# A change to a kernel

A Trainium2 kernel in Tile. Each change is traced through the code before it is run; then its result is given, and at the end why.

## The inputs

From the reference program:

~~~python
D_MODEL = 1024
BATCH = 1
SEQ = 256
DEPTH = 1
HEAD_DIM = 64
CONV_WIDTH = D_MODEL // 4
RET_WIDTH = D_MODEL // 4
ATT_WIDTH = D_MODEL // 2
MIX_WIDTH = CONV_WIDTH + RET_WIDTH + ATT_WIDTH
RET_HEADS = RET_WIDTH // HEAD_DIM
ATT_HEADS = ATT_WIDTH // HEAD_DIM
CONV_K = 31
RET_CHUNK = 128
MOBA_BLOCK = 256
MOBA_TOPK = 3
Q_CHUNK = 32
RMS_EPS = 1e-6
LN_EPS = 1e-5
NEG = -1e30
IN_SIZES = (CONV_WIDTH, CONV_WIDTH, CONV_WIDTH,
            RET_WIDTH, RET_WIDTH, RET_WIDTH, RET_WIDTH,
            ATT_WIDTH, ATT_WIDTH, ATT_WIDTH, ATT_WIDTH)
IN_WIDTH = sum(IN_SIZES)
SPLIT_POINTS = tuple(int(s) for s in np.cumsum(IN_SIZES)[:-1])
kernel_name = "hymba_conv_retention_moba_hybrid"
_drawn_inputs = setup_inputs
def setup_inputs(seed: int = 0) -> dict:
    key = jax.random.key(seed)
    ks = jax.random.split(key, 12)
    f32 = jnp.float32
    x = jax.random.normal(ks[0], (BATCH, SEQ, D_MODEL), f32)
    norm_g = 1.0 + 0.05 * jax.random.normal(ks[1], (DEPTH, D_MODEL), f32)
    w_in = jax.random.normal(ks[2], (DEPTH, D_MODEL, IN_WIDTH), f32) * D_MODEL ** -0.5
    conv_w = jax.random.normal(ks[3], (DEPTH, CONV_K, CONV_WIDTH), f32) * CONV_K ** -0.5
    conv_b = 0.02 * jax.random.normal(ks[4], (DEPTH, CONV_WIDTH), f32)
    conv_ln_g = 1.0 + 0.05 * jax.random.normal(ks[5], (DEPTH, CONV_WIDTH), f32)
    conv_ln_b = 0.02 * jax.random.normal(ks[6], (DEPTH, CONV_WIDTH), f32)
    conv_pw_w = jax.random.normal(ks[7], (DEPTH, CONV_WIDTH, CONV_WIDTH), f32) * CONV_WIDTH ** -0.5
    conv_pw_b = 0.02 * jax.random.normal(ks[8], (DEPTH, CONV_WIDTH), f32)
    w_out = jax.random.normal(ks[9], (DEPTH, MIX_WIDTH, D_MODEL), f32) * MIX_WIDTH ** -0.5
    final_g = 1.0 + 0.05 * jax.random.normal(ks[10], (D_MODEL,), f32)
    return {"x": x, "norm_g": norm_g, "w_in": w_in, "conv_w": conv_w, "conv_b": conv_b,
            "conv_ln_g": conv_ln_g, "conv_ln_b": conv_ln_b, "conv_pw_w": conv_pw_w,
            "conv_pw_b": conv_pw_b, "w_out": w_out, "final_g": final_g}
def setup_inputs(seed=0):
    import zlib
    import numpy as np
    out = dict(_drawn_inputs(seed))
    spreads = {}
    factors = {'conv_b': 8.0, 'conv_ln_g': 5.448, 'conv_ln_b': 8.0, 'conv_pw_b': 8.0}
    for name, (base, spread) in spreads.items():
        noise = np.random.default_rng([zlib.crc32(name.encode()), seed]).standard_normal(out[name].shape)
        drawn = base * np.exp(spread * noise) if base else spread * noise
        out[name] = __import__('jax').numpy.asarray(drawn.astype(out[name].dtype))
    for name, factor in factors.items():
        out[name] = (out[name] * factor).astype(out[name].dtype)
    return out
~~~

## The kernel

This version passes the check below.

~~~python
from contextlib import ExitStack
import numpy as np
import concourse.bass as bass
import concourse.tile as tile
from concourse import mybir
from concourse.masks import make_identity
from concourse._compat import with_exitstack
F32 = mybir.dt.float32
BF16 = mybir.dt.bfloat16
F32R = mybir.dt.float32r
AF = mybir.ActivationFunctionType
ALU = mybir.AluOpType
PSUM = bass.MemoryType.PSUM
P = 128
SEQ = 256
D = 1024
KC = D // P
HD = 64
TAPS = 31
RET_HEADS = 4
ATT_HEADS = 8
GW = 512
WARM = 8
RAW, PARTS = 7, 8
SPLIT_AHEAD, LOAD_AHEAD = 4, 6
ON_DVE = set(range(10))
FILL = {1: 4, 2: 5, 3: 3, 4: 4, 5: 4, 6: 4, 7: 4, 8: 4, 9: 5, 10: 4, 11: 4, 12: 4, 13: 4, 14: 4, 15: 5}
A_VAL, A_GLU, A_GATE, R_Q, R_K, R_V, R_GATE, M_Q, M_K, M_V, M_GATE = (
    0, 256, 512, 768, 1024, 1280, 1536, 1792, 2304, 2816, 3328)
ROW_GROUP = [(M_V, 512), (R_V, 256), (R_GATE, 256)]
SLOTS = [A_VAL, A_GLU, A_VAL + P, A_GLU + P, A_GATE, A_GATE + P,
         M_GATE, M_GATE + P, M_GATE + 2 * P, M_GATE + 3 * P, R_Q, R_K, R_Q + P, R_K + P,
         M_Q, M_K, M_Q + P, M_K + P, M_Q + 2 * P, M_K + 2 * P, M_Q + 3 * P, M_K + 3 * P]
NS = len(SLOTS)
POINT = 21
CH = 32
@with_exitstack
def hybrid(ctx: ExitStack, tc: tile.TileContext, xt, xn, wi, wo, taps, pw, fg, dec, dist, out):
    nc = tc.nc
    const = ctx.enter_context(tc.tile_pool(name="const", bufs=1))
    rawp = ctx.enter_context(tc.tile_pool(name="rawp", bufs=RAW))
    hlp = ctx.enter_context(tc.tile_pool(name="hlp", bufs=PARTS))
    work = ctx.enter_context(tc.tile_pool(name="work", bufs=2))
    psum = ctx.enter_context(tc.tile_pool(name="psum", bufs=7, space=PSUM))
    accp = ctx.enter_context(tc.tile_pool(name="accp", bufs=1, space=PSUM))
    ctx.enter_context(tc.manual_schedule())
    def bank(name):
        return psum.tile([P, 512], F32, name=name, tag="ps")
    w_of = lambda n: nc.const_aps.tensor(1.0, [P, n], BF16)
    p_warm = bank("p_warm")
    for _ in range(WARM):
        nc.tensor.matmul(p_warm, w_of(P), w_of(512), start=True, stop=True)
    tiny = const.tile([P, 2], F32, name="tiny")
    nc.gpsimd.memset(tiny, 0.0)
    nc.scalar.activation(tiny[:, 1:2], tiny[:, 0:1], AF.Silu)
    mhalf = const.tile([P, 8], F32, name="mhalf")
    nc.gpsimd.memset(mhalf, -0.5)
    ident = const.tile([P, P], F32, name="ident")
    make_identity(nc, ident)
    u = const.tile([P, 2, TAPS - 1 + SEQ], F32, name="u")
    nc.gpsimd.memset(u[:, :, :TAPS - 1], 0.0)
    units = []
    for k in range(KC):
        for i in range(2 if k < 2 else 1):
            n = GW if k < 2 else 2 * GW
            units.append((wi, k * 2 * GW + i * GW, n, f"g{k}_{i}"))
    ROWS = len(units)
    at_slot = {}
    for n in range(NS):
        if n == POINT:
            PW = len(units)
            units.append((pw, 0, 512, "pw"))
        at_slot[n] = len(units)
        units.append((wi, 2 * KC * GW + n * KC * P, KC * P, f"s{n}"))
    WO = len(units)
    units += [(wo, h * KC * GW + 2 * i * GW, 2 * GW, f"o{h}_{i}") for i in range(4) for h in range(2)]
    raws, parts = {}, {}
    def load(j):
        src, off, n, name = units[j]
        raws[j] = rawp.tile([P, 1024], F32, name="raw_" + name, tag="raw")[:, :n]
        nc.sync.dma_start(out=raws[j], in_=src[:, off:off + n])
    def high(j):
        n, name = units[j][2:]
        hi = hlp.tile([P, 1024], F32R, name="hi_" + name, tag="hi")[:, :n]
        lo = hlp.tile([P, 1024], F32R, name="lo_" + name, tag="lo")[:, :n]
        nc.scalar.copy(out=hi, in_=raws[j])
        parts[j] = hi, lo
    def low(j):
        hi, lo = parts[j]
        eng = nc.vector if j in ON_DVE else nc.gpsimd
        eng.tensor_tensor(out=lo, in0=raws.pop(j), in1=hi.bitcast(F32), op=ALU.subtract)
    at = {"load": 0, "split": 0}
    def ahead(j):
        while at["load"] < min(len(units), j + LOAD_AHEAD + 1) or at["split"] < min(len(units), j + SPLIT_AHEAD + 1):
            if at["split"] < min(at["load"], j + SPLIT_AHEAD + 1) and at["load"] - at["split"] >= RAW - 1 or \
                    at["load"] >= min(len(units), j + LOAD_AHEAD + 1):
                high(at["split"])
                low(at["split"])
                at["split"] += 1
            else:
                load(at["load"])
                extra.get(at["load"], lambda: None)()
                at["load"] += 1
    xt_sb = const.tile([P, CH + KC * SEQ], F32, name="xt_sb", tag="xt_dec")
    xh = const.tile([P, KC, SEQ], F32R, name="xh")
    xl = const.tile([P, KC, SEQ], F32R, name="xl")
    xn_sb = const.tile([P, 2, D], F32, name="xn_sb")
    ch = const.tile([P, CH], F32, name="ch")
    cb = [ch[:, 8 + c:9 + c] for c in range(2)]
    lng = [ch[:, 10 + c:11 + c] for c in range(2)]
    lnb = [ch[:, 12 + c:13 + c] for c in range(2)]
    pwb = [ch[:, 14 + c:15 + c] for c in range(2)]
    tp = const.tile([P, 2, TAPS], F32, name="tp")
    dec_sb = const.tile([P, RET_HEADS, 384], F32, name="dec_sb", tag="xt_dec")
    dist_sb = const.tile([P, 384], F32, name="dist_sb")
    fg_sb = const.tile([P, D], F32, name="fg_sb")
    def load_x(k):
        a, b = (0 if k == 0 else CH + k * SEQ), CH + (k + 1) * SEQ
        nc.sync.dma_start(out=xt_sb[:, a:b], in_=xt[:, a:b])
    def load_fg():
        nc.sync.dma_start(out=fg_sb, in_=bass.AP(tensor=fg.tensor, offset=fg.offset, ap=[[0, P], [1, D]]))
    extra = {ROWS + 2: lambda: nc.sync.dma_start(out=tp, in_=taps),
             ROWS + 8: lambda: nc.sync.dma_start(out=dec_sb, in_=dec),
             ROWS + 10: lambda: nc.sync.dma_start(out=dist_sb, in_=dist),
             WO + 7: load_fg}
    def x_chunk(k):
        src, g = xt_sb[:, CH + k * SEQ:CH + (k + 1) * SEQ], xt_sb[:, k:k + 1]
        if k == 0:
            nc.vector.tensor_scalar(xh[:, k], src, g, None, op0=ALU.mult)
        else:
            nc.scalar.activation(xh[:, k], src, AF.Copy, scale=g)
        nc.vector.scalar_tensor_tensor(xl[:, k], src, g, xh[:, k].bitcast(F32), op0=ALU.mult, op1=ALU.subtract)
    def rsqrt(dst, src, n, mul, add):
        t = work.tile([P, 8], F32, name="rs_t", tag="rs_t")[:, :n]
        nc.vector.tensor_scalar(t, src, mul, add, op0=ALU.mult, op1=ALU.add)
        nc.gpsimd.tensor_tensor(out=dst, in0=t, in1=mhalf[:, :n], op=ALU.pow)
    ss = const.tile([P, 2], F32, name="ss")
    rstd = const.tile([P, 2], F32, name="rstd")
    rb_sb = const.tile([P, SEQ], F32, name="rb_sb")
    def square(b):
        junk = work.tile([P, D], BF16, name="junk", tag="junk", bufs=1)
        nc.scalar.activation(junk, xn_sb[:, b], AF.Square, accum_out=ss[:, b:b + 1])
    def mm3(p, lh, ll, rh, rl, first, last):
        nc.tensor.matmul(p, lh, rh, start=first, stop=False)
        nc.tensor.matmul(p, ll, rh, start=False, stop=False)
        return nc.tensor.matmul(p, lh, rl, start=False, stop=last)
    pv = [bank(f"p_rows{b}") for b in range(4)]
    def rows(k, pieces):
        for w, part in ((0, 0), (0, 1), (1, 0)):
            for i, hi, lo in pieces:
                for b in range(2):
                    s = slice(b * P, (b + 1) * P)
                    nc.tensor.matmul(pv[2 * i + b], (xl if part else xh)[:, k, s], lo if w else hi,
                                     start=(k == 0 and w == 0 and part == 0), stop=(k == KC - 1 and w == 1))
    j = 0
    load_x(0)
    for k in range(KC):
        mine = [j, j + 1] if k < 2 else [j]
        for m in mine:
            load(m)
        if k < KC - 1:
            load_x(k + 1)
        if k in (3, 5):
            nc.sync.dma_start(out=xn_sb[:, k // 4], in_=xn[:, k // 4])
        high(mine[0])
        x_chunk(k)
        low(mine[0])
        for m in mine[1:]:
            high(m)
            low(m)
        if k in (5, 6):
            square(k - 5)
        if k == 6:
            rsqrt(rstd, ss, 2, 1.0 / D, 1e-6)
        if k < 2:
            for i, m in enumerate(mine):
                rows(k, [(i, *parts.pop(m))])
        else:
            hi, lo = parts.pop(j)
            rows(k, [(i, hi[:, i * GW:(i + 1) * GW], lo[:, i * GW:(i + 1) * GW]) for i in range(2)])
        j += len(mine)
    nc.vector.tensor_copy(out=ch, in_=xt_sb[:, :CH])
    at["load"] = at["split"] = ROWS
    ahead(ROWS - 1)
    rb = bank("p_rb")
    for b in range(2):
        nc.tensor.matmul(rb[:, b * P:(b + 1) * P], rstd[:, b:b + 1].to_broadcast([P, P]), ident, start=True, stop=True)
    nc.scalar.copy(out=rb_sb, in_=rb[:, :SEQ])
    mv = const.tile([P, 2, 512], F32, name="mv")
    rv = const.tile([P, 2, 256], F32, name="rv")
    rgate = const.tile([P, 2, 256], F32, name="rgate")
    for b in range(2):
        nc.scalar.activation(mv[:, b], pv[b], AF.Copy, scale=rstd[:, b:b + 1])
    for b in range(2):
        nc.scalar.activation(rgate[:, b], pv[2 + b][:, 256:], AF.Silu, scale=rstd[:, b:b + 1])
        nc.scalar.activation(rv[:, b], pv[2 + b][:, :256], AF.Copy, scale=rstd[:, b:b + 1])
    def cols(n, between):
        hi, lo = parts.pop(at_slot[n])
        p = bank(f"p_s{n}")[:, :SEQ]
        for k in range(KC):
            s = slice(k * P, (k + 1) * P)
            nc.tensor.matmul(p, hi[:, s], xh[:, k], start=(k == 0), stop=False)
            nc.tensor.matmul(p, hi[:, s], xl[:, k], start=False, stop=False)
        for f in between:
            f()
        for k in range(KC):
            s = slice(k * P, (k + 1) * P)
            nc.tensor.matmul(p, lo[:, s], xh[:, k], start=False, stop=(k == KC - 1))
        return p
    def scaled(dst, p):
        nc.vector.tensor_tensor(out=dst, in0=p, in1=rb_sb, op=ALU.mult)
    yh = const.tile([P, KC, SEQ], F32R, name="yh")
    yl = const.tile([P, KC, SEQ], F32R, name="yl")
    def put_y(c, src):
        nc.scalar.copy(out=yh[:, c], in_=src)
        nc.vector.tensor_tensor(out=yl[:, c], in0=src, in1=yh[:, c].bitcast(F32), op=ALU.subtract)
    gates = const.tile([P, 6, SEQ], F32, name="gates")
    sh = const.tile([P, 2, SEQ], F32R, name="sh")
    sll = const.tile([P, 2, SEQ], F32R, name="sll")
    acc = const.tile([P, 2, SEQ], F32, name="acc")
    sums = accp.tile([P, 2, SEQ], F32, name="sums")
    todo = []
    def glu(c, val, gl):
        sg = work.tile([P, SEQ], F32, name="sg", tag="sg", bufs=1)
        scaled(sg, gl)
        nc.scalar.activation(sg, sg, AF.Sigmoid)
        scaled(val, val)
        nc.vector.tensor_tensor(out=u[:, c, TAPS - 1:], in0=val, in1=sg, op=ALU.mult)
        todo.extend((c, t) for t in range(TAPS))
    def fill(n):
        for c, t in todo[:n]:
            w = tp[:, c, t:t + 1]
            if t == 0:
                nc.vector.tensor_scalar(sums[:, c], u[:, c, :SEQ], w, cb[c], op0=ALU.mult, op1=ALU.add)
            else:
                to = acc if t == TAPS - 1 else sums
                nc.vector.scalar_tensor_tensor(to[:, c], u[:, c, t:t + SEQ], w, sums[:, c],
                                               op0=ALU.mult, op1=ALU.add)
        del todo[:n]
    yn = const.tile([P, 2, 256], F32, name="yn", tag="yn_ro")
    def conv_norm():
        for b in range(2):
            p = bank(f"p_ln{b}")
            for c in range(2):
                nc.tensor.transpose(p[:, c * P:(c + 1) * P], acc[:, c, b * P:(b + 1) * P], ident)
            s6 = work.tile([P, 6], F32, name="ln_s", tag="ln_s")
            mvv = work.tile([P, 2], F32, name="ln_mv", tag="ln_mv")
            rs = work.tile([P, 1], F32, name="ln_r", tag="ln_r")
            nc.vector.bn_stats(out=s6, in_=p[:, :256])
            nc.vector.bn_aggr(out=mvv, in_=s6)
            rsqrt(rs, mvv[:, 1:2], 1, 1.0, 1e-5)
            norms.append((b, p, mvv, rs))
    norms = []
    def conv_back():
        for b, p, mvv, rs in norms:
            nc.vector.tensor_scalar(yn[:, b], p[:, :256], mvv[:, 0:1], rs, op0=ALU.subtract, op1=ALU.mult)
        for c in range(2):
            p = bank(f"p_z{c}")[:, :SEQ]
            for b in range(2):
                nc.tensor.transpose(p[:, b * P:(b + 1) * P], yn[:, b, c * P:(c + 1) * P], ident)
            nc.scalar.activation(sh[:, c], p, AF.Silu, bias=lnb[c], scale=lng[c])
            nc.scalar.activation(p, p, AF.Silu, bias=lnb[c], scale=lng[c])
            nc.vector.tensor_tensor(out=sll[:, c], in0=p, in1=sh[:, c].bitcast(F32), op=ALU.subtract)
    def conv_point():
        pwh, pwl = parts.pop(PW)
        for c in range(2):
            p = bank(f"p_pw{c}")[:, :SEQ]
            for k in range(2):
                s = slice(k * 256 + c * P, k * 256 + (c + 1) * P)
                mm3(p, pwh[:, s], pwl[:, s], sh[:, k], sll[:, k], k == 0, k == 1)
            nc.vector.scalar_tensor_tensor(p, p, pwb[c], gates[:, 4 + c], op0=ALU.add, op1=ALU.mult)
            put_y(c, p)
    rq, rk, st = {}, {}, {}
    def heads(p, name):
        t = work.tile([P, SEQ], F32, name=name, tag=name)
        scaled(t, p)
        return t
    def ret_scores(c):
        ps = [bank(f"p_st{2 * c + a}") for a in range(2)]
        for lhs, rhs, o, n in ((slice(0, P), slice(0, SEQ), 0, 256), (slice(P, SEQ), slice(P, SEQ), 256, P)):
            for a in range(2):
                r = slice(HD * a, HD * (a + 1))
                nc.tensor.matmul(ps[a][:, o:o + n], rk[c][r, lhs], rq[c][r, rhs], start=True, stop=True)
        for a in range(2):
            h = 2 * c + a
            st[h] = work.tile([P, 384], F32, name=f"st{h}", tag="st", bufs=4)
            nc.vector.tensor_tensor(out=st[h], in0=ps[a][:, :384], in1=dec_sb[:, h], op=ALU.mult)
    yr = const.tile([P, 2, 256], F32, name="yr")
    ro = {}
    def ret_values():
        ro[0] = const.tile([P, 2, SEQ], F32, name="ro", tag="yn_ro")
        for c in range(2):
            p = bank(f"p_rot{c}")
            for part in range(2):
                for h in (2 * c, 2 * c + 1):
                    r = slice(HD * (h % 2), HD * (h % 2) + HD)
                    hs = slice(h * HD, (h + 1) * HD)
                    if part == 0:
                        nc.tensor.matmul(p[r, :SEQ], rv[:, 0, hs], st[h][:, :SEQ], start=True, stop=False)
                    else:
                        nc.tensor.matmul(p[r, P:SEQ], rv[:, 1, hs], st[h][:, SEQ:], start=False, stop=True)
            nc.scalar.copy(out=ro[0][:, c], in_=p[:, :SEQ])
    rets = []
    def ret_norm():
        for b in range(2):
            p = bank(f"p_ro{b}")
            for c in range(2):
                nc.tensor.transpose(p[:, c * P:(c + 1) * P], ro[0][:, c, b * P:(b + 1) * P], ident)
            mv_ = work.tile([P, RET_HEADS, 2], F32, name="gn_mv", tag="gn_mv")
            for h in range(RET_HEADS):
                hs = slice(h * HD, (h + 1) * HD)
                s6 = work.tile([P, 6], F32, name="gn_s", tag="gn_s", bufs=4)
                nc.vector.bn_stats(out=s6, in_=p[:, hs])
                nc.vector.bn_aggr(out=mv_[:, h], in_=s6)
            rs = work.tile([P, RET_HEADS], F32, name="gn_r", tag="gn_r")
            rsqrt(rs, mv_[:, :, 1], RET_HEADS, 1.0, 1e-5)
            g3 = rgate[:, b].rearrange("p (h d) -> p h d", d=HD)
            nc.gpsimd.tensor_tensor(out=g3, in0=g3, in1=rs[:, :, None].to_broadcast([P, RET_HEADS, HD]), op=ALU.mult)
            p3 = p[:, :256].rearrange("p (h d) -> p h d", d=HD)
            nc.vector.tensor_tensor(out=p3, in0=p3, in1=mv_[:, :, 0:1].to_broadcast([P, RET_HEADS, HD]),
                                    op=ALU.subtract)
            rets.append(p)
    def ret_back():
        for b, p in enumerate(rets):
            nc.vector.tensor_tensor(out=yr[:, b], in0=p[:, :256], in1=rgate[:, b], op=ALU.mult)
        for c in range(2):
            p = bank(f"p_yr{c}")[:, :SEQ]
            for b in range(2):
                nc.tensor.transpose(p[:, b * P:(b + 1) * P], yr[:, b, c * P:(c + 1) * P], ident)
            put_y(2 + c, p)
    mq, mk, pt, pr, sms, bias = {}, {}, {}, {}, {}, {}
    def alibi(hp):
        for h in (2 * hp, 2 * hp + 1):
            bias[h] = work.tile([P, 384], F32, name=f"bias{h}", tag="bias", bufs=2)
            nc.scalar.mul(bias[h], dist_sb, -8.0 * 2.0 ** (-8.0 * (h + 1) / ATT_HEADS))
    def scores(hp):
        ps = [bank(f"p_sc{hp}{a}") for a in range(2)]
        for lhs, n, o in ((slice(P, 256), 256, 0), (slice(0, P), P, 256)):
            for a in range(2):
                r = slice(HD * a, HD * (a + 1))
                nc.tensor.matmul(ps[a][:, o:o + n], mq[hp][r, lhs], mk[hp][r, :n], start=True, stop=True)
        for a in range(2):
            h = 2 * hp + a
            lg = work.tile([P, 384], F32, name="lg", tag="lg")
            pr[h] = work.tile([P, 384], F32, name="pr", tag="pr", bufs=3)
            mn = work.tile([P, 2], F32, name="mn", tag="mn")
            sms[h] = work.tile([P, 2], F32, name="sm", tag="sm")
            for i, s in enumerate((slice(0, 256), slice(256, 384))):
                nc.vector.tensor_tensor_reduce(lg[:, s], ps[a][:, s], bias[h][:, s], -0.125, 3.0e38,
                                               ALU.add, ALU.min, mn[:, i:i + 1])
                nc.scalar.activation(pr[h][:, s], lg[:, s], AF.Exp, bias=mn[:, i:i + 1], scale=-1.0,
                                     accum_out=sms[h][:, i:i + 1])
    def soft(hp):
        for h in (2 * hp, 2 * hp + 1):
            ri = work.tile([P, 2], F32, name="ri", tag="ri")
            nc.vector.reciprocal(ri, sms[h])
            for i, s in enumerate((slice(0, 256), slice(256, 384))):
                nc.scalar.activation(pr[h][:, s], pr[h][:, s], AF.Copy, scale=ri[:, i:i + 1])
    def turn(hp):
        for a in range(2):
            h = 2 * hp + a
            p = bank(f"p_pt{h}")
            for o, s in ((0, 256), (P, 0), (256, P)):
                nc.tensor.transpose(p[:, o:o + P], pr[h][:, s:s + P], ident)
            pt[h] = work.tile([P, 384], F32, name="pt", tag="pt", bufs=2)
            (nc.scalar.copy if a else nc.vector.tensor_copy)(out=pt[h], in_=p[:, :384])
    def values(hp):
        p = bank(f"p_o{hp}")
        for part in range(2):
            for a in range(2):
                h = 2 * hp + a
                hs = slice(h * HD, (h + 1) * HD)
                r = slice(HD * a, HD * (a + 1))
                if part == 0:
                    nc.tensor.matmul(p[r, :256], mv[:, 0, hs], pt[h][:, :256], start=True, stop=False)
                else:
                    nc.tensor.matmul(p[r, P:256], mv[:, 1, hs], pt[h][:, 256:384], start=False, stop=True)
        p = p[:, :SEQ]
        nc.vector.tensor_tensor(out=p, in0=p, in1=gates[:, hp], op=ALU.mult)
        put_y(4 + hp, p)
    first, mid, then = {}, {}, {}
    def plan(table, n, f, *args):
        table.setdefault(n, []).append(lambda: f(*args))
    plan(mid, 12, ret_scores, 0)
    plan(mid, 14, ret_scores, 1)
    plan(mid, 16, ret_values)
    plan(mid, 17, ret_norm)
    plan(mid, 20, ret_back)
    plan(mid, 18, conv_norm)
    plan(mid, 20, conv_back)
    plan(then, POINT, conv_point)
    for hp in range(4):
        n = 16 + 2 * hp
        plan(first, n - 1, alibi, hp)
        plan(mid, n, scores, hp)
        plan(first, n + 1, soft, hp)
        plan(mid, n + 1, turn, hp)
        plan(mid, n + 2, values, hp)
    got = {}
    for n in range(NS):
        ahead(at_slot[n])
        for f in first.get(n, ()):
            f()
        p = got[n] = cols(n, mid.get(n, ()))
        if n < 4:
            if n % 2:
                glu(n // 2, got[n - 1], p)
        elif n < 10:
            g = gates[:, n if n < 6 else n - 6]
            scaled(g, p)
            nc.scalar.activation(g, g, AF.Silu)
        else:
            m = (n - 10) // 2 if n < 14 else (n - 14) // 2
            name = ("r" if n < 14 else "m") + ("k" if n % 2 else "q")
            {"rq": rq, "rk": rk, "mq": mq, "mk": mk}[name][m] = heads(p, name)
        for f in then.get(n, ()):
            f()
        fill(FILL.get(n, 0))
    ss2 = const.tile([P, 2, 3], F32, name="ss2")
    ps = {}
    def out_part(half, b, c0, k):
        p = ps[half, b, c0]
        n = p.shape[1]
        hi, lo = parts[WO + 2 * (k // 2) + half]
        c0 += (k % 2) * GW
        s = slice(b * P, (b + 1) * P)
        mm3(p, yh[:, k, s], yl[:, k, s], hi[:, c0:c0 + n], lo[:, c0:c0 + n], k == 0, k == KC - 1)
    keys = [(half, b, c0, n) for b in range(2) for half in range(2)
            for c0, n in (((0, 256), (256, 256)) if half and b else ((0, 512),))]
    for half, b, c0, n in keys:
        ps[half, b, c0] = bank(f"p_out{half}{b}{c0}")[:, :n]
    for k in range(4):
        ahead(WO + 2 * k)
        for f in first.get(NS + k, ()):
            f()
        for half, b, c0, _ in keys[:2]:
            out_part(half, b, c0, k)
        for f in mid.get(NS + k, ()):
            f()
        for half, b, c0, _ in keys[2:]:
            out_part(half, b, c0, k)
        for f in then.get(NS + k, ()):
            f()
    for b in range(2):
        rs = slice(b * P, (b + 1) * P)
        pieces = [key for key in ps if key[1] == b]
        t = work.tile([P, 2], F32, name="fin_t", tag="fin_t")
        r = work.tile([P, 1], F32, name="fin_r", tag="fin_r")
        for i, (half, _, c0) in enumerate(pieces):
            for k in range(4, 8):
                out_part(half, b, c0, k)
            p = ps[half, b, c0]
            n = p.shape[1]
            cs = slice(half * GW + c0, half * GW + c0 + n)
            y = xn_sb[:, b, cs]
            now, old = t[:, i % 2:i % 2 + 1], t[:, 1 - i % 2:2 - i % 2]
            nc.vector.tensor_tensor(out=y, in0=p, in1=y, op=ALU.add)
            if i != 2:
                junk = work.tile([P, D], BF16, name="junk", tag="junk", bufs=1)
                nc.scalar.activation(junk[:, :n], y, AF.Square, accum_out=ss2[:, b, i:i + 1])
            if i == 0:
                nc.gpsimd.tensor_tensor(out=y, in0=y, in1=fg_sb[:, cs], op=ALU.mult)
                nc.vector.tensor_scalar(now, ss2[:, b, 0:1], 1.0 / D, 1e-6, op0=ALU.mult, op1=ALU.add)
            elif i == 1:
                nc.vector.scalar_tensor_tensor(now, ss2[:, b, i:i + 1], 1.0 / D, old, op0=ALU.mult, op1=ALU.add)
            else:
                sq = work.tile([P, 256], F32, name="sq", tag="sq", bufs=1)
                nc.vector.tensor_tensor_reduce(sq, y, y, 1.0 / D, old, ALU.mult, ALU.add, now)
        nc.gpsimd.tensor_tensor(out=r, in0=now, in1=mhalf[:, :1], op=ALU.pow)
        for cs in (slice(0, 256), slice(256, GW)) if b else (slice(0, GW),):
            nc.scalar.activation(xn_sb[:, b, cs], xn_sb[:, b, cs], AF.Copy, scale=r)
            nc.scalar.dma_start(out=out[rs, cs], in_=xn_sb[:, b, cs])
        nc.vector.scalar_tensor_tensor(xn_sb[:, b, GW:], xn_sb[:, b, GW:], r, fg_sb[:, GW:],
                                       op0=ALU.mult, op1=ALU.mult)
        nc.sync.dma_start(out=out[rs, GW:], in_=xn_sb[:, b, GW:])
def _constants():
    h = np.arange(RET_HEADS, dtype=np.float64)
    log_g = np.log1p(-np.exp2(-5.0 - h))
    j = np.arange(P)[:, None]
    i = np.arange(SEQ)[None, :]
    diff = np.concatenate([i - j, (i - j)[:, :P]], axis=1).astype(np.float64)
    dec = np.where(diff >= 0, np.exp(log_g[:, None, None] * np.maximum(diff, 0.0)), 0.0) * HD ** -0.5
    p = np.arange(P)[:, None]
    d = np.concatenate([P + p - np.arange(SEQ)[None, :], p - np.arange(P)[None, :]], axis=1).astype(np.float64)
    dist = np.where(d >= 0, d, 1e35)
    return (np.ascontiguousarray(dec.transpose(1, 0, 2).astype(np.float32)), dist.astype(np.float32))
def kernel(x, norm_g, w_in, conv_w, conv_b, conv_ln_g, conv_ln_b, conv_pw_w, conv_pw_b, w_out, final_g):
    import concourse.bacc as _bacc
    from concourse.bass_utils import run_bass_kernel_spmd as _run
    f = lambda a: np.ascontiguousarray(np.asarray(a))
    x2 = f(x)[0]
    w3 = f(w_in)[0].reshape(KC, P, -1).transpose(1, 0, 2)
    groups = [ROW_GROUP] + [[(a, P)] for a in SLOTS]
    wi = np.concatenate(
        [np.concatenate([w3[:, :, a:a + n] for a, n in g], axis=2).reshape(P, -1) for g in groups], axis=1)
    wo3 = f(w_out)[0].reshape(KC, P, D).transpose(1, 0, 2)
    wo = np.concatenate([wo3[:, :, h * GW:(h + 1) * GW].reshape(P, -1) for h in range(2)], axis=1)
    by_part = lambda a: f(a)[0].reshape(-1, P).T
    chan = np.concatenate([by_part(norm_g), by_part(conv_b), by_part(conv_ln_g), by_part(conv_ln_b),
                           by_part(conv_pw_b), np.zeros((P, 16), np.float32)], axis=1)
    dec, dist = _constants()
    arrays = {
        "xt": np.concatenate([chan, x2.reshape(SEQ, KC, P).transpose(2, 1, 0).reshape(P, -1)], axis=1),
        "xn": x2.reshape(2, P, D).transpose(1, 0, 2),
        "wi": wi,
        "wo": wo,
        "taps": f(conv_w)[0].reshape(TAPS, 2, P).transpose(2, 1, 0),
        "pw": f(conv_pw_w)[0].reshape(2, P, 256).transpose(1, 0, 2).reshape(P, -1),
        "fg": f(final_g),
        "dec": dec,
        "dist": dist,
    }
    arrays = {"in_" + k: np.ascontiguousarray(v) for k, v in arrays.items()}
    nc = _bacc.Bacc("TRN2", target_bir_lowering=False, num_devices=1)
    args = [nc.dram_tensor(k, v.shape, mybir.dt.from_np(v.dtype), kind="ExternalInput").ap()
            for k, v in arrays.items()]
    args.append(nc.dram_tensor("out_0", (SEQ, D), F32, kind="ExternalOutput").ap())
    with tile.TileContext(nc, schedule_with_timeline_sim=True) as tc:
        hybrid(tc, *args)
    r = _run(nc, [arrays], core_ids=[0])
    return r.results[0]["out_0"].reshape(1, SEQ, D)
~~~

## The check

Each version is built for the chip and then run in the instruction-level simulator with its race detector on. The run must end, and the outputs must be finite and agree with the reference within bounds. A version can fail by a data race, a semaphore race, a deadlock, NaN or inf, wrong values, a read of memory that it has not written, or a refusal by the build. The simulator fills memory that was never written with NaN and refuses most reads of bytes that still belong to an earlier tile. Tile gives a tile its slot at its first write; tiles of one tag take their slots in the order in which the code first writes them, while other ready work may be reordered; a deadlock over slots is found when the kernel is built.

## Change 1, to the kernel above

~~~diff
--- before.py
+++ after.py
@@ -23,19 +23,19 @@
 WARM = 8
 RAW, PARTS = 7, 8
 SPLIT_AHEAD, LOAD_AHEAD = 4, 6
-ON_DVE = set(range(10))
-FILL = {1: 4, 2: 5, 3: 3, 4: 4, 5: 4, 6: 4, 7: 4, 8: 4, 9: 5, 10: 4, 11: 4, 12: 4, 13: 4, 14: 4, 15: 5}
+ON_DVE = set(range(11))
 A_VAL, A_GLU, A_GATE, R_Q, R_K, R_V, R_GATE, M_Q, M_K, M_V, M_GATE = (
     0, 256, 512, 768, 1024, 1280, 1536, 1792, 2304, 2816, 3328)
-ROW_GROUP = [(M_V, 512), (R_V, 256), (R_GATE, 256)]
-SLOTS = [A_VAL, A_GLU, A_VAL + P, A_GLU + P, A_GATE, A_GATE + P,
-         M_GATE, M_GATE + P, M_GATE + 2 * P, M_GATE + 3 * P, R_Q, R_K, R_Q + P, R_K + P,
-         M_Q, M_K, M_Q + P, M_K + P, M_Q + 2 * P, M_K + 2 * P, M_Q + 3 * P, M_K + 3 * P]
-NS = len(SLOTS)
-POINT = 21
+FIRST = [(A_VAL, P), (A_GLU, P), (A_VAL + P, P), (A_GLU + P, P), (R_V, 256), (R_GATE, 256)]
+STEPS = ["rq0", "rk0", "rq1", "rk1", "ag0", "ag1"] + [f"mv{i}" for i in range(4)] + \
+    [f"mg{i}" for i in range(4)] + ["mq0", "pw"] + [f"{a}{i}" for i in range(4) for a in ("mq", "mk")][1:]
+SLOT = {"rq": R_Q, "rk": R_K, "ag": A_GATE, "mq": M_Q, "mk": M_K}
+ROW = {"mv": M_V, "mg": M_GATE}
 CH = 32
+FILL = {"rq0": 4, "rk0": 5, "rq1": 4, "rk1": 4, "ag0": 4, "ag1": 5, "mv0": 5, "mv1": 5, "mv2": 5, "mv3": 5, "mg0": 5,
+        "mg1": 5, "mg2": 6}
 @with_exitstack
-def hybrid(ctx: ExitStack, tc: tile.TileContext, xt, xn, wi, wo, taps, pw, fg, dec, dist, out):
+def hybrid(ctx: ExitStack, tc: tile.TileContext, xt, xn, wi, wo, taps, pw, fg, dec, bias, out):
     nc = tc.nc
     const = ctx.enter_context(tc.tile_pool(name="const", bufs=1))
     rawp = ctx.enter_context(tc.tile_pool(name="rawp", bufs=RAW))
@@ -52,7 +52,7 @@
         nc.tensor.matmul(p_warm, w_of(P), w_of(512), start=True, stop=True)
     tiny = const.tile([P, 2], F32, name="tiny")
     nc.gpsimd.memset(tiny, 0.0)
-    nc.scalar.activation(tiny[:, 1:2], tiny[:, 0:1], AF.Silu)
+    nc.scalar.activation(tiny[:, 1:2], tiny[:, 0:1], AF.Sigmoid)
     mhalf = const.tile([P, 8], F32, name="mhalf")
     nc.gpsimd.memset(mhalf, -0.5)
     ident = const.tile([P, P], F32, name="ident")
@@ -65,13 +65,14 @@
             n = GW if k < 2 else 2 * GW
             units.append((wi, k * 2 * GW + i * GW, n, f"g{k}_{i}"))
     ROWS = len(units)
-    at_slot = {}
-    for n in range(NS):
-        if n == POINT:
-            PW = len(units)
-            units.append((pw, 0, 512, "pw"))
-        at_slot[n] = len(units)
-        units.append((wi, 2 * KC * GW + n * KC * P, KC * P, f"s{n}"))
+    at_step, off = {}, KC * 2 * GW
+    for name in STEPS:
+        at_step[name] = len(units)
+        if name == "pw":
+            units.append((pw, 0, 512, name))
+        else:
+            units.append((wi, off, 2 * GW, name))
+            off += 2 * GW
     WO = len(units)
     units += [(wo, h * KC * GW + 2 * i * GW, 2 * GW, f"o{h}_{i}") for i in range(4) for h in range(2)]
     raws, parts = {}, {}
@@ -112,16 +113,21 @@
     pwb = [ch[:, 14 + c:15 + c] for c in range(2)]
     tp = const.tile([P, 2, TAPS], F32, name="tp")
     dec_sb = const.tile([P, RET_HEADS, 384], F32, name="dec_sb", tag="xt_dec")
-    dist_sb = const.tile([P, 384], F32, name="dist_sb")
+    bias_sb = {0: const.tile([P, 4, 384], F32, name="bias0")}
     fg_sb = const.tile([P, D], F32, name="fg_sb")
     def load_x(k):
         a, b = (0 if k == 0 else CH + k * SEQ), CH + (k + 1) * SEQ
         nc.sync.dma_start(out=xt_sb[:, a:b], in_=xt[:, a:b])
     def load_fg():
         nc.sync.dma_start(out=fg_sb, in_=bass.AP(tensor=fg.tensor, offset=fg.offset, ap=[[0, P], [1, D]]))
-    extra = {ROWS + 2: lambda: nc.sync.dma_start(out=tp, in_=taps),
-             ROWS + 8: lambda: nc.sync.dma_start(out=dec_sb, in_=dec),
-             ROWS + 10: lambda: nc.sync.dma_start(out=dist_sb, in_=dist),
+    def load_bias(i):
+        if i:
+            bias_sb[i] = const.tile([P, 4, 384], F32, name="bias1", tag="xt_dec")
+        nc.sync.dma_start(out=bias_sb[i], in_=bias[:, 4 * i:4 * i + 4])
+    extra = {ROWS + 1: lambda: nc.sync.dma_start(out=tp, in_=taps),
+             ROWS + 3: lambda: nc.sync.dma_start(out=dec_sb, in_=dec),
+             ROWS + 9: lambda: load_bias(0),
+             ROWS + 13: lambda: load_bias(1),
              WO + 7: load_fg}
     def x_chunk(k):
         src, g = xt_sb[:, CH + k * SEQ:CH + (k + 1) * SEQ], xt_sb[:, k:k + 1]
@@ -144,14 +150,19 @@
         nc.tensor.matmul(p, lh, rh, start=first, stop=False)
         nc.tensor.matmul(p, ll, rh, start=False, stop=False)
         return nc.tensor.matmul(p, lh, rl, start=False, stop=last)
-    pv = [bank(f"p_rows{b}") for b in range(4)]
-    def rows(k, pieces):
+    pa = [bank(f"p_a{i}")[:, :SEQ] for i in range(4)]
+    pv = [bank(f"p_rv{b}") for b in range(2)]
+    def first_block(k, pieces):
         for w, part in ((0, 0), (0, 1), (1, 0)):
             for i, hi, lo in pieces:
-                for b in range(2):
-                    s = slice(b * P, (b + 1) * P)
-                    nc.tensor.matmul(pv[2 * i + b], (xl if part else xh)[:, k, s], lo if w else hi,
-                                     start=(k == 0 and w == 0 and part == 0), stop=(k == KC - 1 and w == 1))
+                wt, xs = lo if w else hi, xl if part else xh
+                flags = dict(start=(k == 0 and w == 0 and part == 0), stop=(k == KC - 1 and w == 1))
+                if i == 0:
+                    for c in range(4):
+                        nc.tensor.matmul(pa[c], wt[:, c * P:(c + 1) * P], xs[:, k], **flags)
+                else:
+                    for b in range(2):
+                        nc.tensor.matmul(pv[b], xs[:, k, b * P:(b + 1) * P], wt, **flags)
     j = 0
     load_x(0)
     for k in range(KC):
@@ -174,10 +185,10 @@
             rsqrt(rstd, ss, 2, 1.0 / D, 1e-6)
         if k < 2:
             for i, m in enumerate(mine):
-                rows(k, [(i, *parts.pop(m))])
+                first_block(k, [(i, *parts.pop(m))])
         else:
             hi, lo = parts.pop(j)
-            rows(k, [(i, hi[:, i * GW:(i + 1) * GW], lo[:, i * GW:(i + 1) * GW]) for i in range(2)])
+            first_block(k, [(i, hi[:, i * GW:(i + 1) * GW], lo[:, i * GW:(i + 1) * GW]) for i in range(2)])
         j += len(mine)
     nc.vector.tensor_copy(out=ch, in_=xt_sb[:, :CH])
     at["load"] = at["split"] = ROWS
@@ -187,16 +198,12 @@
         nc.tensor.matmul(rb[:, b * P:(b + 1) * P], rstd[:, b:b + 1].to_broadcast([P, P]), ident, start=True, stop=True)
     nc.scalar.copy(out=rb_sb, in_=rb[:, :SEQ])
     mv = const.tile([P, 2, 512], F32, name="mv")
+    mg = const.tile([P, 2, 512], F32, name="mg")
     rv = const.tile([P, 2, 256], F32, name="rv")
     rgate = const.tile([P, 2, 256], F32, name="rgate")
-    for b in range(2):
-        nc.scalar.activation(mv[:, b], pv[b], AF.Copy, scale=rstd[:, b:b + 1])
-    for b in range(2):
-        nc.scalar.activation(rgate[:, b], pv[2 + b][:, 256:], AF.Silu, scale=rstd[:, b:b + 1])
-        nc.scalar.activation(rv[:, b], pv[2 + b][:, :256], AF.Copy, scale=rstd[:, b:b + 1])
-    def cols(n, between):
-        hi, lo = parts.pop(at_slot[n])
-        p = bank(f"p_s{n}")[:, :SEQ]
+    def slot(name, between):
+        hi, lo = parts.pop(at_step[name])
+        p = bank("p_" + name)[:, :SEQ]
         for k in range(KC):
             s = slice(k * P, (k + 1) * P)
             nc.tensor.matmul(p, hi[:, s], xh[:, k], start=(k == 0), stop=False)
@@ -207,6 +214,24 @@
             s = slice(k * P, (k + 1) * P)
             nc.tensor.matmul(p, lo[:, s], xh[:, k], start=False, stop=(k == KC - 1))
         return p
+    row_banks = {}
+    def row(name, between):
+        hi, lo = parts.pop(at_step[name])
+        g, i = name[:2], int(name[2])
+        if i == 0:
+            row_banks[g] = [bank(f"p_{g}{b}") for b in range(2)]
+        for w in range(2):
+            if w:
+                for f in between:
+                    f()
+            for k in (2 * i, 2 * i + 1):
+                s = slice((k % 2) * GW, (k % 2 + 1) * GW)
+                for part in range(2 - w):
+                    for b in range(2):
+                        nc.tensor.matmul(row_banks[g][b], (xl if part else xh)[:, k, b * P:(b + 1) * P],
+                                         (lo if w else hi)[:, s], start=(k == 0 and w == 0 and part == 0),
+                                         stop=(k == KC - 1 and w == 1))
+        return row_banks[g]
     def scaled(dst, p):
         nc.vector.tensor_tensor(out=dst, in0=p, in1=rb_sb, op=ALU.mult)
     yh = const.tile([P, KC, SEQ], F32R, name="yh")
@@ -214,7 +239,7 @@
     def put_y(c, src):
         nc.scalar.copy(out=yh[:, c], in_=src)
         nc.vector.tensor_tensor(out=yl[:, c], in0=src, in1=yh[:, c].bitcast(F32), op=ALU.subtract)
-    gates = const.tile([P, 6, SEQ], F32, name="gates")
+    agate = const.tile([P, 2, SEQ], F32, name="agate")
     sh = const.tile([P, 2, SEQ], F32R, name="sh")
     sll = const.tile([P, 2, SEQ], F32R, name="sll")
     acc = const.tile([P, 2, SEQ], F32, name="acc")
@@ -237,7 +262,7 @@
                 nc.vector.scalar_tensor_tensor(to[:, c], u[:, c, t:t + SEQ], w, sums[:, c],
                                                op0=ALU.mult, op1=ALU.add)
         del todo[:n]
-    yn = const.tile([P, 2, 256], F32, name="yn", tag="yn_ro")
+    yn = const.tile([P, 2, 256], F32, name="yn")
     def conv_norm():
         for b in range(2):
             p = bank(f"p_ln{b}")
@@ -262,13 +287,13 @@
             nc.scalar.activation(p, p, AF.Silu, bias=lnb[c], scale=lng[c])
             nc.vector.tensor_tensor(out=sll[:, c], in0=p, in1=sh[:, c].bitcast(F32), op=ALU.subtract)
     def conv_point():
-        pwh, pwl = parts.pop(PW)
+        pwh, pwl = parts.pop(at_step["pw"])
         for c in range(2):
             p = bank(f"p_pw{c}")[:, :SEQ]
             for k in range(2):
                 s = slice(k * 256 + c * P, k * 256 + (c + 1) * P)
                 mm3(p, pwh[:, s], pwl[:, s], sh[:, k], sll[:, k], k == 0, k == 1)
-            nc.vector.scalar_tensor_tensor(p, p, pwb[c], gates[:, 4 + c], op0=ALU.add, op1=ALU.mult)
+            nc.vector.scalar_tensor_tensor(p, p, pwb[c], agate[:, c], op0=ALU.add, op1=ALU.mult)
             put_y(c, p)
     rq, rk, st = {}, {}, {}
     def heads(p, name):
@@ -286,26 +311,15 @@
             st[h] = work.tile([P, 384], F32, name=f"st{h}", tag="st", bufs=4)
             nc.vector.tensor_tensor(out=st[h], in0=ps[a][:, :384], in1=dec_sb[:, h], op=ALU.mult)
     yr = const.tile([P, 2, 256], F32, name="yr")
-    ro = {}
+    rets = []
     def ret_values():
-        ro[0] = const.tile([P, 2, SEQ], F32, name="ro", tag="yn_ro")
-        for c in range(2):
-            p = bank(f"p_rot{c}")
-            for part in range(2):
-                for h in (2 * c, 2 * c + 1):
-                    r = slice(HD * (h % 2), HD * (h % 2) + HD)
-                    hs = slice(h * HD, (h + 1) * HD)
-                    if part == 0:
-                        nc.tensor.matmul(p[r, :SEQ], rv[:, 0, hs], st[h][:, :SEQ], start=True, stop=False)
-                    else:
-                        nc.tensor.matmul(p[r, P:SEQ], rv[:, 1, hs], st[h][:, SEQ:], start=False, stop=True)
-            nc.scalar.copy(out=ro[0][:, c], in_=p[:, :SEQ])
-    rets = []
-    def ret_norm():
         for b in range(2):
             p = bank(f"p_ro{b}")
-            for c in range(2):
-                nc.tensor.transpose(p[:, c * P:(c + 1) * P], ro[0][:, c, b * P:(b + 1) * P], ident)
+            for h in range(RET_HEADS):
+                hs = slice(h * HD, (h + 1) * HD)
+                nc.tensor.matmul(p[:, hs], st[h][:, b * P:(b + 1) * P], rv[:, 0, hs], start=True, stop=(b == 0))
+                if b:
+                    nc.tensor.matmul(p[:, hs], st[h][:, SEQ:], rv[:, 1, hs], start=False, stop=True)
             mv_ = work.tile([P, RET_HEADS, 2], F32, name="gn_mv", tag="gn_mv")
             for h in range(RET_HEADS):
                 hs = slice(h * HD, (h + 1) * HD)
@@ -328,94 +342,104 @@
             for b in range(2):
                 nc.tensor.transpose(p[:, b * P:(b + 1) * P], yr[:, b, c * P:(c + 1) * P], ident)
             put_y(2 + c, p)
-    mq, mk, pt, pr, sms, bias = {}, {}, {}, {}, {}, {}
-    def alibi(hp):
-        for h in (2 * hp, 2 * hp + 1):
-            bias[h] = work.tile([P, 384], F32, name=f"bias{h}", tag="bias", bufs=2)
-            nc.scalar.mul(bias[h], dist_sb, -8.0 * 2.0 ** (-8.0 * (h + 1) / ATT_HEADS))
+    mq, mk, pt, pr, sms, po = {}, {}, {}, {}, {}, {}
     def scores(hp):
         ps = [bank(f"p_sc{hp}{a}") for a in range(2)]
         for lhs, n, o in ((slice(P, 256), 256, 0), (slice(0, P), P, 256)):
             for a in range(2):
                 r = slice(HD * a, HD * (a + 1))
                 nc.tensor.matmul(ps[a][:, o:o + n], mq[hp][r, lhs], mk[hp][r, :n], start=True, stop=True)
+        sms[hp] = work.tile([P, 2, 2], F32, name="sm", tag="sm")
         for a in range(2):
             h = 2 * hp + a
-            lg = work.tile([P, 384], F32, name="lg", tag="lg")
-            pr[h] = work.tile([P, 384], F32, name="pr", tag="pr", bufs=3)
-            mn = work.tile([P, 2], F32, name="mn", tag="mn")
-            sms[h] = work.tile([P, 2], F32, name="sm", tag="sm")
-            for i, s in enumerate((slice(0, 256), slice(256, 384))):
-                nc.vector.tensor_tensor_reduce(lg[:, s], ps[a][:, s], bias[h][:, s], -0.125, 3.0e38,
-                                               ALU.add, ALU.min, mn[:, i:i + 1])
-                nc.scalar.activation(pr[h][:, s], lg[:, s], AF.Exp, bias=mn[:, i:i + 1], scale=-1.0,
-                                     accum_out=sms[h][:, i:i + 1])
-    def soft(hp):
-        for h in (2 * hp, 2 * hp + 1):
-            ri = work.tile([P, 2], F32, name="ri", tag="ri")
-            nc.vector.reciprocal(ri, sms[h])
-            for i, s in enumerate((slice(0, 256), slice(256, 384))):
-                nc.scalar.activation(pr[h][:, s], pr[h][:, s], AF.Copy, scale=ri[:, i:i + 1])
+            pr[h] = work.tile([P, 384], F32, name="pr", tag="st", bufs=4)
+            mn = work.tile([P, 2], F32, name="mn", tag="mn", bufs=4)
+            for b, s in ((1, slice(0, 256)), (0, slice(256, 384))):
+                nc.vector.tensor_tensor_reduce(ps[a][:, s], ps[a][:, s], bias_sb[h // 4][:, h % 4, s], -0.125, 3.0e38,
+                                               ALU.add, ALU.min, mn[:, b:b + 1])
+                nc.scalar.activation(pr[h][:, s], ps[a][:, s], AF.Exp, bias=mn[:, b:b + 1], scale=-1.0,
+                                     accum_out=sms[hp][:, b, a:a + 1])
     def turn(hp):
         for a in range(2):
             h = 2 * hp + a
             p = bank(f"p_pt{h}")
             for o, s in ((0, 256), (P, 0), (256, P)):
                 nc.tensor.transpose(p[:, o:o + P], pr[h][:, s:s + P], ident)
-            pt[h] = work.tile([P, 384], F32, name="pt", tag="pt", bufs=2)
+            pt[h] = work.tile([P, 384], F32, name="pt", tag="pt", bufs=3)
             (nc.scalar.copy if a else nc.vector.tensor_copy)(out=pt[h], in_=p[:, :384])
+        ri = work.tile([P, 2, 2], F32, name="ri", tag="ri")
+        nc.vector.reciprocal(ri, sms[hp])
+        sms[hp] = ri
     def values(hp):
-        p = bank(f"p_o{hp}")
-        for part in range(2):
+        p = bank(f"p_o{hp}")[:, :SEQ].rearrange("p (b c) -> p b c", c=P)
+        for b in range(2):
             for a in range(2):
                 h = 2 * hp + a
-                hs = slice(h * HD, (h + 1) * HD)
-                r = slice(HD * a, HD * (a + 1))
-                if part == 0:
-                    nc.tensor.matmul(p[r, :256], mv[:, 0, hs], pt[h][:, :256], start=True, stop=False)
-                else:
-                    nc.tensor.matmul(p[r, P:256], mv[:, 1, hs], pt[h][:, 256:384], start=False, stop=True)
-        p = p[:, :SEQ]
-        nc.vector.tensor_tensor(out=p, in0=p, in1=gates[:, hp], op=ALU.mult)
+                hs, d = slice(h * HD, (h + 1) * HD), slice(a * HD, (a + 1) * HD)
+                nc.tensor.matmul(p[:, b, d], pt[h][:, b * P:(b + 1) * P], mv[:, 0, hs], start=True, stop=(b == 0))
+                if b:
+                    nc.tensor.matmul(p[:, b, d], pt[h][:, 256:], mv[:, 1, hs], start=False, stop=True)
+        p4 = p.rearrange("p b (a d) -> p b a d", d=HD)
+        nc.vector.tensor_tensor(out=p4, in0=p4, in1=sms[hp][:, :, :, None].to_broadcast([P, 2, 2, HD]), op=ALU.mult)
+        po[hp] = work.tile([P, 2, P], F32, name="po", tag="po")
+        nc.vector.tensor_tensor(out=po[hp], in0=p, in1=mg[:, :, hp * P:(hp + 1) * P], op=ALU.mult)
+    def back(hp):
+        p = bank(f"p_y{hp}")[:, :SEQ]
+        for b in range(2):
+            nc.tensor.transpose(p[:, b * P:(b + 1) * P], po[hp][:, b], ident)
         put_y(4 + hp, p)
     first, mid, then = {}, {}, {}
-    def plan(table, n, f, *args):
-        table.setdefault(n, []).append(lambda: f(*args))
-    plan(mid, 12, ret_scores, 0)
-    plan(mid, 14, ret_scores, 1)
-    plan(mid, 16, ret_values)
-    plan(mid, 17, ret_norm)
-    plan(mid, 20, ret_back)
-    plan(mid, 18, conv_norm)
-    plan(mid, 20, conv_back)
-    plan(then, POINT, conv_point)
+    def plan(table, name, f, *args):
+        table.setdefault(name, []).append(lambda: f(*args))
+    def after(name, n):
+        order = [s for s in STEPS if s != "pw"] + [f"o{k}" for k in range(4)]
+        return order[order.index(name) + n]
+    for c in range(2):
+        plan(mid, after(f"rk{c}", 1), ret_scores, c)
+    plan(mid, "mv0", ret_values)
+    plan(mid, "mv2", ret_back)
+    plan(mid, "mg3", conv_norm)
+    plan(mid, "mq0", conv_back)
+    plan(mid, "mq1", conv_point)
     for hp in range(4):
-        n = 16 + 2 * hp
-        plan(first, n - 1, alibi, hp)
-        plan(mid, n, scores, hp)
-        plan(first, n + 1, soft, hp)
-        plan(mid, n + 1, turn, hp)
-        plan(mid, n + 2, values, hp)
-    got = {}
-    for n in range(NS):
-        ahead(at_slot[n])
-        for f in first.get(n, ()):
+        k = f"mk{hp}"
+        plan(mid, after(k, 1), scores, hp)
+        plan(then, after(k, 2), turn, hp)
+        plan(mid, after(k, 3), values, hp)
+        plan(mid, after(k, 4), back, hp)
+    glu(0, pa[0], pa[1])
+    glu(1, pa[2], pa[3])
+    for b in range(2):
+        nc.scalar.activation(rgate[:, b], pv[b][:, 256:], AF.Silu, scale=rstd[:, b:b + 1])
+        nc.scalar.activation(rv[:, b], pv[b][:, :256], AF.Copy, scale=rstd[:, b:b + 1])
+    for name in STEPS:
+        g, i = name[:2], name[-1]
+        ahead(at_step[name])
+        for f in first.get(name, ()):
             f()
-        p = got[n] = cols(n, mid.get(n, ()))
-        if n < 4:
-            if n % 2:
-                glu(n // 2, got[n - 1], p)
-        elif n < 10:
-            g = gates[:, n if n < 6 else n - 6]
-            scaled(g, p)
-            nc.scalar.activation(g, g, AF.Silu)
+        between = mid.get(name, ())
+        if g == "pw":
+            for f in between:
+                f()
+        elif g in ROW:
+            ps = row(name, between)
+            if i == "3":
+                for b in range(2):
+                    if g == "mv":
+                        nc.scalar.activation(mv[:, b], ps[b], AF.Copy, scale=rstd[:, b:b + 1])
+                    else:
+                        nc.scalar.activation(mg[:, b], ps[b], AF.Silu, scale=rstd[:, b:b + 1])
         else:
-            m = (n - 10) // 2 if n < 14 else (n - 14) // 2
-            name = ("r" if n < 14 else "m") + ("k" if n % 2 else "q")
-            {"rq": rq, "rk": rk, "mq": mq, "mk": mk}[name][m] = heads(p, name)
-        for f in then.get(n, ()):
+            p = slot(name, between)
+            if g == "ag":
+                t = agate[:, int(i)]
+                scaled(t, p)
+                nc.scalar.activation(t, t, AF.Silu)
+            else:
+                {"rq": rq, "rk": rk, "mq": mq, "mk": mk}[g][int(i)] = heads(p, g)
+        for f in then.get(name, ()):
             f()
-        fill(FILL.get(n, 0))
+        fill(FILL.get(name, 0))
     ss2 = const.tile([P, 2, 3], F32, name="ss2")
     ps = {}
     def out_part(half, b, c0, k):
@@ -431,15 +455,13 @@
         ps[half, b, c0] = bank(f"p_out{half}{b}{c0}")[:, :n]
     for k in range(4):
         ahead(WO + 2 * k)
-        for f in first.get(NS + k, ()):
-            f()
         for half, b, c0, _ in keys[:2]:
             out_part(half, b, c0, k)
-        for f in mid.get(NS + k, ()):
+        for f in mid.get(f"o{k}", ()):
             f()
         for half, b, c0, _ in keys[2:]:
             out_part(half, b, c0, k)
-        for f in then.get(NS + k, ()):
+        for f in then.get(f"o{k}", ()):
             f()
     for b in range(2):
         rs = slice(b * P, (b + 1) * P)
@@ -482,15 +504,21 @@
     dec = np.where(diff >= 0, np.exp(log_g[:, None, None] * np.maximum(diff, 0.0)), 0.0) * HD ** -0.5
     p = np.arange(P)[:, None]
     d = np.concatenate([P + p - np.arange(SEQ)[None, :], p - np.arange(P)[None, :]], axis=1).astype(np.float64)
-    dist = np.where(d >= 0, d, 1e35)
-    return (np.ascontiguousarray(dec.transpose(1, 0, 2).astype(np.float32)), dist.astype(np.float32))
+    slopes = 8.0 * 2.0 ** (-8.0 * (np.arange(ATT_HEADS) + 1.0) / ATT_HEADS)
+    bias = -slopes[:, None] * np.where(d >= 0, d, 1e35)[:, None, :]
+    return (np.ascontiguousarray(dec.transpose(1, 0, 2).astype(np.float32)), bias.astype(np.float32))
 def kernel(x, norm_g, w_in, conv_w, conv_b, conv_ln_g, conv_ln_b, conv_pw_w, conv_pw_b, w_out, final_g):
     import concourse.bacc as _bacc
     from concourse.bass_utils import run_bass_kernel_spmd as _run
     f = lambda a: np.ascontiguousarray(np.asarray(a))
     x2 = f(x)[0]
     w3 = f(w_in)[0].reshape(KC, P, -1).transpose(1, 0, 2)
-    groups = [ROW_GROUP] + [[(a, P)] for a in SLOTS]
+    groups = [FIRST]
+    for name in STEPS:
+        if name[:2] in SLOT:
+            groups.append([(SLOT[name[:2]] + int(name[2]) * P, P)])
+        elif name[-1] == "0" and name[:2] in ROW:
+            groups.append([(ROW[name[:2]], GW)])
     wi = np.concatenate(
         [np.concatenate([w3[:, :, a:a + n] for a, n in g], axis=2).reshape(P, -1) for g in groups], axis=1)
     wo3 = f(w_out)[0].reshape(KC, P, D).transpose(1, 0, 2)
@@ -498,7 +526,7 @@
     by_part = lambda a: f(a)[0].reshape(-1, P).T
     chan = np.concatenate([by_part(norm_g), by_part(conv_b), by_part(conv_ln_g), by_part(conv_ln_b),
                            by_part(conv_pw_b), np.zeros((P, 16), np.float32)], axis=1)
-    dec, dist = _constants()
+    dec, bias = _constants()
     arrays = {
         "xt": np.concatenate([chan, x2.reshape(SEQ, KC, P).transpose(2, 1, 0).reshape(P, -1)], axis=1),
         "xn": x2.reshape(2, P, D).transpose(1, 0, 2),
@@ -508,7 +536,7 @@
         "pw": f(conv_pw_w)[0].reshape(2, P, 256).transpose(1, 0, 2).reshape(P, -1),
         "fg": f(final_g),
         "dec": dec,
-        "dist": dist,
+        "bias": bias,
     }
     arrays = {"in_" + k: np.ascontiguousarray(v) for k, v in arrays.items()}
     nc = _bacc.Bacc("TRN2", target_bir_lowering=False, num_devices=1)
~~~

### Trace

**1. The hunks in order.**
- Constants: `ON_DVE` grows to 11 units; `FIRST`, `STEPS` (23 names, `pw` at index 15) and a named `FILL` replace `SLOTS`.
- Signature: `dist` becomes `bias`. The warm-up activation becomes Sigmoid.
- `units`: 10 row units, steps at 10..32, `WO` = 33.
- `bias0` is a new const tile; `bias1` joins tag `xt_dec`; `extra` triggers move to units 11, 13, 19, 23.
- `pa` (4 banks) and `pv` (2 banks) on tag `ps`; `first_block` replaces `rows`.
- `mg`, `row`, `row_banks` are new; `agate` replaces `gates`; `yn` leaves tag `yn_ro`.
- `ret_values` absorbs `ret_norm`; `ro` and its transposes go.
- `scores` works in place in PSUM, `pr` joins tag `st`; `alibi`, `soft` go; `turn`, `values` are rewritten and `back` is new.
- New plan, new step loop, output loop keyed by `o{k}`; host `bias` and `groups`.

**2. Weights.** `FIRST` is 4·128 + 512 = 1024 columns per k. Slot groups are 8·128 = 1024; `mv` and `mg` groups are 8·512 = four units each, unit i holding k = 2i, 2i+1, which is what `(k % 2) * GW` selects. `pw` does not advance `off`. Offsets agree.

**3. Flags.** In `row`, `start` is set only at k = 0, w = 0, part = 0, one bank per b. In `ret_values` b = 1 and `values` b = 1, each `start=True` is followed at once by its `start=False` partner on the same columns. The Trainium skill, "PSUM — Partial Sum Buffer", states that a first matmul clears written-bits over the bank but not data, so finished column groups survive.

**4. Taps.** `FILL` sums 4+5+4+4+4+5+5·6+6 = 62 = 2·31, ending after `mg2`; `conv_norm` runs in `mg3`. Both `glu` calls precede the loop. `tp` loads at unit 11, inside `ahead(ROWS - 1)`, which loads units 10..15. `acc` is complete before its transposes.

**5. Tag `xt_dec`, one slot.** `dec_sb` is written at unit 13, traced after the `ch` copy, the last reader of `xt_sb`. `bias1` is written at unit 23, loaded when j + 7 > 23, so at step `mv1` (j = 17); the last `dec_sb` reader is `ret_scores(1)` in `ag0`. `bias0` loads at j = 13 and is first read in `mq1`. The chain has no cycle.

**6. Tag `st`, four slots.** `st0..3` die in `ret_values` (`mv0`). `pr0,1` are written in `mq1` and read after `mk1`; `pr2,3` are written in `mq2`. At most four are alive.

**7. Weight slots, tags `hi` and `lo`, eight each.** `conv_point` reads unit 25 in `mq1` (j = 27), when splits reach 31: 25, 27..31 are six. At the output, `o0` is j = 33; `ahead(33)` splits to 37, `ahead(35)` to 39, `ahead(37)` to 40. Units 33..40 are exactly eight, and `mk3` (32) is done.

**8. Banks in the first block.** `p_warm` has no reader after its matmuls. `pa`×4, `pv`×2 and `p_rb` make seven of seven. `p_rq0` waits for a release from `rb_sb`'s copy or `glu`, none of which waits on later PE work.

**9. Banks in the step loop.** `mv2`: row banks 2, `p_ro` 2, `p_yr` 2, six. `mg3`: 2 + `p_ln` 2. `mq0`: `p_mq0`, `p_ln` 2, `p_z` 2. `mq1`: `p_mq1`, `p_pw` 2, `p_sc` 2, five; `conv_point` is planned before `scores(0)`. `mq2`: `p_mq2`, `p_sc` 2, `p_o0`, plus `p_pt0,1` draining, six. All fit.

**10. Banks in the output loop.** The order for `after` ends mq3, mk3, o0..o3. For hp = 2: scores `mq3`, turn after `mk3`, values `o0`, back `o1`. For hp = 3: scores `o0`, turn after `o1`, values `o2`, back `o3`. `keys` has five banks, each taking its slot at first write.
- `o0`: `keys[:2]` take two. `mid["o0"]` holds `values(2)` then `scores(3)`: `p_o2`, `p_sc30`, `p_sc31`, five. `keys[2:]` need three, eight in all, but `p_o2` is freed by the `po[2]` multiply, which needs only earlier PE work. Seven.
- `o1`: `back(2)` needs one; the `p_sc` banks are freed by the Exp activations. `turn(3)` then takes two, five + two = seven, after `p_y2` is released by `put_y`.
- `o2`: `p_o3` follows the `pt` copies. `o3`: `p_y3`.

One question remains: the five `p_out` tiles are created before `p_o2` but three are first written after it. Slots go by first write, so creation order does not block; the count never needs an eighth bank held by later work.

**11. Reads of `yh` in the output loop.** `o0..o3` read chunks 0..3, written in `mq1` and `mv2`. Chunks 4..7 are read after `o3`; `back(3)` writes chunk 7 in `o3`.

**12. Small tags.** `sm` has two slots: `sm[0]` written in `mq1`, read by the reciprocal after `mk1`; `sm[1]` written in `mq2`. `ri` is written after `mk1` and read in `mq2`. `pt` has three: `pt0,1` die in `mq2`, before `turn(1)` after `mk2`. `po[0]` is written in `mq2` and read in `mk2`. `mq`, `mk` have two slots; `mq0` is last read in `mq1`'s `scores(0)`, before `mq2`.

**13. Values.** In `scores`, columns 0:256 are query block 1 (b = 1), 256:384 block 0 (b = 0), and `sms[:, b, a]` is fully written. `turn` yields `pt` = [q0·k0, q1·k0, q1·k1] with keys on partitions, so `pt[:, b*P:(b+1)*P]` with `mv[:, 0]` and `pt[:, 256:]` with `mv[:, 1]` are right; `p4` is [p, b, a, d], matching `ri`. `st` has keys on partitions likewise. The host bias peaks at −4·1e35, finite in fp32; times −0.125 it is 5e34, and Exp of its negation gives 0. Each Vector instruction has one PSUM tensor input, as the same skill page requires; PSUM writes are 4-byte; GpSimd touches only `rgate` and `rs`.

**14. SBUF per partition.** `rawp` 7·4096 = 28672; `hlp` 16·4096 = 65536; sum 94208.
Const: tiny 32, mhalf 32, ident 512, u 2288→2304, `xt_dec` 8320, xh+xl 16384, xn 8192, ch 128, tp 256, bias0 6144, fg 4096, ss 32, rstd 32, rb_sb 1024, mv 4096, mg 4096, rv 2048, rgate 2048, yh+yl 16384, agate 2048, sh+sll 4096, acc 2048, yn 2048, yr 2048, ss2 32: 88480.
Work: junk 2048, sg 1024, rq/rk/mq/mk 8192, st 6144, pt 4608, po 2048, sq 1024, small tags about 900: about 26000.
Total about 208700 bytes. The Trainium skill, "SBUF — State Buffer", gives about 208 KiB = 212992 usable. Against the passing code: const +1536 (bias0 for dist +4608, mg +4096, agate −4096... recount: 4608+4096−4096 = +4608); work −3072 bias, −3072 lg, −4608 pr, +1536 pt, +2048 po = −7168. The net is a shrink of about 2.5 KiB, so it fits.

**15. Forecast.** No fault was followed to a failure. The riskiest place is the seven-of-seven bank use in `o0`, closed by `nc.vector.tensor_tensor(out=po[hp], in0=p, ...)` releasing `p_o2` before the last `p_out` write. A slot deadlock at build is the next most likely outcome; a pass is expected.

Verdict before the run: it passes the check (chance of passing: 66 in 100).

### Result

The version passed the check.

## Why change 1 passed

A near version produced NaN or inf:

~~~text
NonfiniteError: p_ln0_886 has 16384 nan elements, 50%
~~~

From that version to this one:

~~~diff
--- before.py
+++ after.py
@@ -399,6 +399,6 @@
     plan(mid, "mv0", ret_values)
     plan(mid, "mv2", ret_back)
-    plan(then, "mg2", conv_norm)
-    plan(then, "mg3", conv_back)
+    plan(mid, "mg3", conv_norm)
+    plan(mid, "mq0", conv_back)
     plan(mid, "mq1", conv_point)
     for hp in range(4):
~~~

The tightest place is the handover from the convolution taps to `conv_norm`. The rule comes from the code. `fill` writes `acc[:, c]` only on the last tap (`to = acc if t == TAPS - 1 else sums`), and in the step loop the `then` table runs before `fill(FILL.get(name, 0))`.

The running totals of `FILL` are 4, 9, 13, 17, 21, 26, 31 (`mv0`), 36, 41, 46, 51, 56 (`mg1`), 62 (`mg2`). So `acc[:, 0]` is written in the fill of `mv0`, and `acc[:, 1]` only in the fill that ends `mg2`.

The near version has `plan(then, "mg2", conv_norm)`. Its transposes are traced after 56 taps, with taps 25 to 30 of c = 1 still in `todo`. The transpose for c = 1 copies unwritten `acc[:, 1]`, which the simulator fills with NaN, into `p_ln0[:, 128:256]`. That is 128·128 = 16384 elements, half of the 32768 in `p[:, :256]`, which matches the count and the 50% in the message. The reader is likely `bn_stats`; the message does not name it.

`plan(mid, "mg3", conv_norm)` puts the read after the last fill. Moving `conv_back` to `mq0` leaves it after `conv_norm`, as it also was in the near version. On a chip the near version would likely read stale bytes (not run).

The trace in hindsight. Step 4 decided it: `FILL` recounts to 62, "ending after `mg2`; `conv_norm` runs in `mg3`". It did not note that `then` runs before `fill`, which rules out every hook of `mg2` for `conv_norm` and leaves only the `first` table of `mg3` as an earlier safe one. Step 15 ranked the `o0` banks riskiest instead.

Step 13 is false in "GpSimd touches only `rgate` and `rs`". GpSimd also runs `low` for units 11 to 40, the `pow` in `rsqrt`, the memsets and the `fg_sb` multiply, all in SBUF.

Step 14's const total recounts to 88480 and its net to −2560 bytes, leaving out the two slots added to tag `mn`; "small tags about 900" was an estimate. The pass settles the slot-deadlock and SBUF-space doubts for the build.

To carry over. When a change reschedules work that is drained in pieces by a table such as `FILL`, add up the running totals and find the step in which the final write of the result is traced. Then check that its reader's hook is traced after that point, taking the order of hooks inside one loop trip into account.
